# A change to a kernel

A Trainium2 kernel in raw Bass. Each change is traced through the code before it is run; then its result is given, and at the end why.

## The inputs

From the reference program:

~~~python
D_MODEL = 1024
BATCH = 1
SEQ = 512
DEPTH = 2
DEC_BATCH = 8
DEC_SEQ = 8
PAST_LEN = 2048
PAGE_SIZE = 128
MIX = D_MODEL
N_MIXERS = 4
GROUP_W = MIX // N_MIXERS
HEAD_DIM = 64
HEADS = GROUP_W // HEAD_DIM
CHUNK = 128
ROPE_BASE = 10000.0
FORGET_BIAS = 3.0
MOE_GROUPS = 4
EXPERTS_PER_GROUP = 4
N_EXPERTS = MOE_GROUPS * EXPERTS_PER_GROUP
TOP_K_IN_GROUP = 2
D_EXPERT = D_MODEL // 4
ALPHA = (2 * DEPTH) ** 0.25
BETA = (8 * DEPTH) ** -0.25
LN_EPS = 1e-5
RMS_EPS = 1e-6
COL_NAMES = ('a_u', 'a_v', 'b_q', 'b_k', 'b_v', 'b_g', 'c_q', 'c_k', 'c_v', 'c_o', 'c_i', 'c_f', 'd_q', 'd_k', 'd_v', 'd_f')
COL_WIDTHS = (GROUP_W,) * 10 + (HEADS, HEADS) + (GROUP_W,) * 3 + (HEADS,)
D_IN = sum(COL_WIDTHS)
VALUE_COLS = ('b_v', 'c_v', 'd_v')
kernel_name = 'hymba_style_hybrid_decoder_step'
~~~

The reference program's inputs, by name, type and shape:

~~~text
x_prompt: float32 [1, 512, 1024]
x_sample: float32 [8, 8, 1024]
cache_k: float32 [2, 160, 128, 4, 64]
cache_v: float32 [2, 160, 128, 4, 64]
cache_logf: float32 [2, 160, 128, 4]
page_table: int32 [8, 16]
state_ret: float32 [2, 8, 4, 64, 64]
state_mlstm_c: float32 [2, 8, 4, 64, 64]
state_mlstm_n: float32 [2, 8, 4, 64]
state_mlstm_m: float32 [2, 8, 4]
w_in: float32 [2, 1024, 3340]
b_in: float32 [2, 3340]
w_s: float32 [2, 4, 128, 128]
b_s: float32 [2, 4, 128]
g_mix: float32 [2, 1024]
w_out: float32 [2, 1024, 1024]
ln1_g: float32 [2, 1024]
ln1_b: float32 [2, 1024]
w_rg: float32 [2, 1024, 4]
b_rg: float32 [2, 4]
w_re: float32 [2, 4, 1024, 4]
b_re: float32 [2, 4, 4]
w1: float32 [2, 16, 1024, 256]
w3: float32 [2, 16, 1024, 256]
w2: float32 [2, 16, 256, 1024]
ln2_g: float32 [2, 1024]
ln2_b: float32 [2, 1024]
~~~

## The kernel

This version passes the check below. Parts that the changes do not touch are left out, as marked.

~~~python
import numpy as np
from contextlib import ExitStack
import concourse.bass as bass
from concourse import mybir
from concourse.alu_op_type import AluOpType as ALU
F32 = mybir.dt.float32
U32 = mybir.dt.uint32
I32 = mybir.dt.int32
ACT = mybir.ActivationFunctionType
AX = mybir.AxisListType
P = 128
D_MODEL = 1024
SEQ = 512
DEPTH = 2
DEC_BATCH = 8
DEC_SEQ = 8
PAST_LEN = 2048
PAGE_SIZE = 128
N_PAGES = PAST_LEN // PAGE_SIZE
N_POOL = (5 * DEC_BATCH * N_PAGES) // 4
HEADS = 4
HD = 64
GW = HEADS * HD
PAIRS = HEADS // 2
EXPERTS = 16
GROUPS = 4
D_EXPERT = D_MODEL // 4
ALPHA = (2 * DEPTH) ** 0.25
LN_EPS = 1e-5
RMS_EPS = 1e-6
SCALE = HD ** -0.5
KD = D_MODEL // P
NT = SEQ // P + 1
NP = NT - 1
NS = DEC_BATCH * DEC_SEQ
TOK = SEQ + NS
TOP_K = 2
BLOCK = P
MORE = TOP_K * TOK // (BLOCK + 1)
MORE_PER_EXPERT = -(-TOK // BLOCK) - 1
N_BLOCKS = EXPERTS + MORE
assert MORE % 2 == 0
KPP = PAST_LEN // P
RPP = PAGE_SIZE // KPP
BP = DEC_BATCH // 2
NEG = -1e30
RESET = -3e38
# ... lines 48 to 53 left out
D_IN = _at
SLAB = 512
N_SLABS = -(-D_IN // SLAB)
MERGED = ("a_u", "b_q", "c_q", "d_q")
def make_tables():
# ... lines 59 to 67 left out
    def put(name, a):
        a = np.asarray(a, np.float64)
        a = a.reshape(a.shape[0], -1)
        full = np.zeros((P, a.shape[1]), f)
        full[:a.shape[0]] = a.astype(f)
        parts.append((name, full))
# ... lines 74 to 112 left out
    put("c_dec_s", np.tile(np.exp(log_g * DEC_SEQ), (P, 1)))
# ... lines 114 to 121 left out
    put("rank", np.tile(np.arange(GROUPS, 0, -1), (P, 1)))
    put("before", s < t)
    e = np.arange(EXPERTS)
    put("first_row", np.tile(e * BLOCK, (P, 1)))
    put("more_row", np.tile(EXPERTS * BLOCK - BLOCK - e * BLOCK, (P, 1)))
    put("count", np.tile(np.arange(MORE), (P, 1)))
    put("experts", np.tile(e, (P, 1)))
# ... lines 129 to 133 left out
TABLE_COLS, TABLES = make_tables()
class Due:
    def __init__(self):
        self.n = {}
    def __call__(self, sem, k=1):
        self.n[sem.name] = self.n.get(sem.name, 0) + k
        return self.n[sem.name]
def b3(ap, n):
    return ap.unsqueeze(2).to_broadcast([ap.shape[0], ap.shape[1], n])
def rep(ap, n):
    return ap.unsqueeze(1).to_broadcast([ap.shape[0], n, ap.shape[1]])
def decoder(nc, d):
    ctx = ExitStack()
    with ctx:
        def sb(name, shape, dt=F32):
            return ctx.enter_context(nc.sbuf_tensor(name, shape, dt))
        signals = []
        def sig(name):
            s = ctx.enter_context(nc.semaphore(name))
            signals.append(s)
            return s
        tab = sb("tab", [P, TABLES.shape[1]])
        def T(name, n=P):
            at, w = TABLE_COLS[name]
            return tab[0:n, at:at + w]
# ... lines 159 to 163 left out
        vbuf = sb("vbuf", [P, KPP * GW])
# ... lines 165 to 180 left out
        xd = nc.dram_tensor("expert_in", (N_BLOCKS * BLOCK, D_MODEL), F32, kind="Internal").ap()
        yd = nc.dram_tensor("expert_out", (N_BLOCKS * BLOCK, D_MODEL), F32, kind="Internal").ap()
        ps = ctx.enter_context(nc.psum_tensor("ps", [P, 8, SLAB], F32))
        zt = z[:, :].rearrange("p (t c) -> p t c", t=NT)
        xTv = xT[:, :].rearrange("p (k n) -> p k n", k=KD)
        def Z(t, name, n=P, w=GW):
            c = COLS[name]
            return zt[0:n, t, c:c + w]
        def Zall(name, w=GW):
            c = COLS[name]
            return zt[:, :, c:c + w]
        cut = [0]
        def stat(w):
            cut[0] += w
            assert cut[0] <= 600, cut[0]
            return small[:, cut[0] - w:cut[0]]
        def carve(tensor, start, *dims):
            n = int(np.prod(dims))
            v = tensor[:, start:start + n]
            if len(dims) == 2:
                v = v.rearrange("p (a b) -> p a b", b=dims[1])
            if len(dims) == 3:
                v = v.rearrange("p (a b c) -> p a b c", b=dims[1], c=dims[2])
            return v
# ... lines 205 to 232 left out
        NK = KPP + 1
        HQ = HEADS * DEC_SEQ
# ... lines 235 to 253 left out
        yg = carve(z, 0, NT, TOP_K, D_MODEL)
        moe_small = carve(z, 10240, 2000)
        r_at = [0]
        def rview(*dims):
            n = int(np.prod(dims))
            r_at[0] += n
            assert r_at[0] <= 2000
            return carve(moe_small, r_at[0] - n, *dims)
        r_gm, r_gw, r_v1, r_v2, r_vd, r_ex, r_w1, r_w2, r_m = [rview(NT) for _ in range(9)]
        r_goh, r_gd, r_ge, r_el, r_oh1, r_oh2, r_e2l = [rview(NT, 4) for _ in range(7)]
        r_t16 = rview(NT, GROUPS, 4)
        r_hot = [rview(NT, EXPERTS) for _ in range(TOP_K)]
        r_pick = rview(NT, EXPERTS)
        r_pos, r_row = rview(NT, EXPERTS), rview(NT, EXPERTS)
        r_tot, r_nb, r_cum, r_more = [rview(EXPERTS) for _ in range(4)]
        r_owner3 = rview(MORE, EXPERTS)
        r_plan = rview(N_BLOCKS + 1)
        r_even = rview(MORE // 2)
        r_rowf = rview(NT, TOP_K)
        w13 = [ring[:, s, :].rearrange("p (w k f) -> p w k f", w=2, k=KD) for s in range(2)]
        w2 = [ring[:, 2, s * 2048:(s + 1) * 2048].rearrange("p (f n) -> p f n", f=2) for s in range(2)]
        slab = [ring[:, s, :].rearrange("p (k n) -> p k n", k=KD) for s in range(3)]
        CACHE_STEPS = 8 * (DEC_BATCH + 1)
        MT, BC, NEW = 260, 388, 420
        CU = HEADS * (HD + 1)
        rows = [P] * NP + [NS]
        tiles = range(NT)
        s_tab = ctx.enter_context(nc.semaphore("tables_loaded"))
        s_x0 = ctx.enter_context(nc.semaphore("tokens_loaded"))
        s_zero = ctx.enter_context(nc.semaphore("tails_zeroed"))
        s_idx = ctx.enter_context(nc.semaphore("rows_numbered"))
        s_fill = ctx.enter_context(nc.semaphore("expert_in_filled"))
        with nc.Block() as block:
            @block.sync
            def _(sp):
                sp.dma_start(tab[:, :], d["tables"]).then_inc(s_tab, 16)
                for i in range(N_PAGES):
                    sp.dma_start(pages[i * RPP:(i + 1) * RPP, :],
                                 d["page_table"][:, i:i + 1].rearrange("b o -> o b").to_broadcast([RPP, DEC_BATCH]),
                                 allow_slow_non_contiguous=True).then_inc(s_tab, 16)
                sp.dma_start(x[:, 0:NP, :], d["x_prompt"].rearrange("o (t p) n -> p (o t) n", p=P)).then_inc(s_x0, 16)
                sp.dma_start(x[0:NS, NP, :], d["x_sample"].rearrange("b s n -> (b s) n")).then_inc(s_x0, 16)
                sp.wait_ge(s_zero, 1)
                sp.wait_ge(s_x0, 32)
            @block.vector
            def _(dve):
                dve.memset(zero[:, :], 0.0).then_inc(s_zero, 1)
                dve.memset(x[NS:P, NP, :], 0.0)
                dve.memset(zt[NS:P, NP, :], 0.0)
                dve.wait_ge(s_tab, 16 * (1 + N_PAGES))
                dve.tensor_scalar(idx_f[:, :], pages[:, :], float(RPP), T("sub_row"), ALU.mult, ALU.add).then_inc(s_idx, 1)
# ... lines 305 to 325 left out
        chain_v = sig("chain_v")
# ... lines 327 to 397 left out
        e_ym = sig("e_ym")
        e_tot = sig("e_tot")
        rms_s = sig("rms_s")
        rms_r = sig("rms_r")
        merged = sig("merged")
        m_ps = sig("m_ps")
        m_sb = sig("m_sb")
        wout_in = sig("wout_in")
        o_ps = sig("o_ps")
        o_var = sig("o_var")
        o_rstd = sig("o_rstd")
        ln_n = sig("ln_n")
        ln_par = sig("ln_par")
        h_ps = sig("h_ps")
        sil_sb = sig("sil_sb")
        y_ps = sig("y_ps")
        w13_in0 = sig("w13_in0")
        w13_in1 = sig("w13_in1")
        w2_in0 = sig("w2_in0")
        w2_in1 = sig("w2_in1")
        r_ps = sig("r_ps")
        r_w = sig("r_w")
        r_exp = sig("r_exp")
        r_lg = sig("r_lg")
        r_e2 = sig("r_e2")
# ... lines 423 to 426 left out
        y_init = sig("y_init")
        y_free = sig("y_free")
        r_picked = sig("r_picked")
        r_pos_ps = sig("r_pos_ps")
# ... lines 431 to 440 left out
        k_in = [ctx.enter_context(nc.semaphore(f"k_gathered{i}")) for i in range(2)]
        v_in = ctx.enter_context(nc.semaphore("v_gathered"))
        l_in = ctx.enter_context(nc.semaphore("logf_gathered"))
        x_sent = ctx.enter_context(nc.semaphore("tokens_sent"))
        y_back = [ctx.enter_context(nc.semaphore(f"outputs_back{t}")) for t in range(NT)]
# ... lines 446 to 480 left out
        def v4(ap):
            return ap.rearrange("p t (h e) -> p t h e", h=HEADS)
        def th(ap, a=NT):
            return ap.rearrange("p (t h) -> p t h", t=a)
        def over_e(ap4, n=HD):
            return ap4.unsqueeze(3).to_broadcast([*ap4.shape, n])
        def heads(ap, w=HD):
            return ap.rearrange("p (h e) -> p h e", e=w)
        def by_par(ap):
            return ap.rearrange("p (b a) e -> p a b e", a=2)
        with nc.Fori(0, DEPTH) as layer:
            L = bass.ds(layer, 1)
            with nc.Block() as block:
                @block.sync
                def _(sp):
                    sp.dma_start(vbuf[:, 0:D_IN], d["b_in"][L, :].to_broadcast([P, D_IN])).then_inc(bias_in, 16)
                    w_in_l = d["w_in"][L].rearrange("o (k p) c -> p (o k) c", p=P)
                    w_slab = (w_slab0, w_slab1, w_slab2)
                    def load_slab(g):
                        w = min(SLAB, D_IN - g * SLAB)
                        sp.dma_start(slab[g % 3][:, :, 0:w], w_in_l[:, :, g * SLAB:g * SLAB + w]).then_inc(w_slab[g % 3], 16)
                    for g in range(3):
                        load_slab(g)
                    with sp.If(layer < 1):
                        for rows_d in (xd, yd):
                            sp.dma_start(rows_d.rearrange("(p a) (c n) -> p (a c) n", p=P, n=P),
                                         zero[:, :].unsqueeze(1).to_broadcast([P, N_BLOCKS * D_MODEL // P, P])).then_inc(s_fill, 16)
                    ws_l = d["w_s"][L].rearrange("o h t s -> t (o h) s")
                    bs_l = d["b_s"][L].rearrange("o h t -> t (o h)")
# ... lines 510 to 533 left out
                    for i, name in enumerate(("ln1_g", "ln1_b", "ln2_g", "ln2_b")):
                        sp.dma_start(vbuf[:, i * D_MODEL:(i + 1) * D_MODEL],
                                     d[name][L, :].to_broadcast([P, D_MODEL])).then_inc(ln_par, 16)
                    sp.wait_ge(m_ps, 2 * NT)
                    sp.dma_start(wr[:, :, 0:GROUPS], d["w_rg"][L].rearrange("o (k p) g -> p (o k) g", p=P)).then_inc(r_w, 16)
# ... lines 539 to 545 left out
                    def load_w13(e, s):
                        sp.dma_start(w13[s][:, 0], d["w1"][e].rearrange("o (p k) f -> p (o k) f", p=P)).then_inc(w13_in[s], 16)
                        sp.dma_start(w13[s][:, 1], d["w3"][e].rearrange("o (p k) f -> p (o k) f", p=P)).then_inc(w13_in[s], 16)
                    def load_w2(e, s):
                        sp.dma_start(w2[s], d["w2"][e].rearrange("o (p f) n -> p (o f) n", p=P)).then_inc(w2_in[s], 16)
                    def expert_of(k):
                        return bass.ds(layer * EXPERTS + sp.value_load(plan[0:1, bass.ds(k, 1)], min_val=0, max_val=EXPERTS - 1), 1)
# ... lines 553 to 566 left out
                @block.gpsimd
                def _(pool):
                    ck = d["cache_k"].rearrange("l n (a b) h e -> (l n a) (b h e)", b=KPP // 2)
                    cv = d["cache_v"].rearrange("l n (a b) h e -> (l n a) (b h e)", b=KPP)
                    cl = d["cache_logf"].rearrange("l n (a b) h -> (l n a) (b h)", b=KPP)
                    def gather(to, table, b, sem):
                        pool.indirect_dma_start(to, None, table, bass.IndirectOffsetOnAxis(idx_u[:, b:b + 1], 0)).then_inc(sem, 16)
                    pool.wait_ge(idx_set, 2)
                    def gather_keys(b, half):
                        w = KPP * GW // 2
                        pool.indirect_dma_start(kbuf[:, half * w:(half + 1) * w], None, ck,
                                                bass.IndirectOffsetOnAxis(idx_k[:, half, b:b + 1], 0)).then_inc(k_in[half], 16)
                    for half in range(2):
                        gather_keys(0, half)
                    pool.wait_ge(z_sb, NT * N_SLABS)
                    gather(vbuf[:, :], cv, 0, v_in)
                    for b in range(DEC_BATCH):
                        gather(lfg[:, b, :, :].rearrange("p a b -> p (a b)"), cl, b, l_in)
                    for b in range(DEC_BATCH):
                        if b < DEC_BATCH - 1:
                            for half in range(2):
                                pool.wait_ge(e_kps, 8 * b + 4 * (half + 1))
                                gather_keys(b + 1, half)
                        if b > 0:
                            pool.wait_ge(e_pv, b)
                            gather(vbuf[:, :], cv, b, v_in)
                    pool.wait_ge(s_fill, 32)
                    pool.wait_ge(planned, 1)
                    for t in tiles:
                        n = rows[t]
                        for c in range(TOP_K):
                            pool.indirect_dma_start(xd, bass.IndirectOffsetOnAxis(rows_u[0:n, t, c:c + 1], 0), x[0:n, t, :], None).then_inc(x_sent, 16)
                    pool.wait_ge(y_stored, 1)
                    for t in tiles:
                        n = rows[t]
                        for c in range(TOP_K):
                            pool.indirect_dma_start(yg[0:n, t, c, :], None, yd, bass.IndirectOffsetOnAxis(rows_u[0:n, t, c:c + 1], 0)).then_inc(y_back[t], 16)
                @block.scalar
                def _(act):
                    due = Due()
                    own = Due()
                    def link(ins):
                        ins.then_inc(chain_a, 1)
                        act.wait_ge(chain_a, own(chain_a))
                    def f(out, in_, fn, **kw):
                        return nc.scalar.activation(out, in_, fn, **kw)
                    def rsqrt(out, in_, eps, scale, sem):
                        link(f(out, in_, ACT.Ln, scale=scale, bias=eps))
                        f(out, out, ACT.Exp, scale=-0.5).then_inc(sem, 1)
                    def store(out, in_, **kw):
                        act.dma_start(out, in_, **kw).then_inc(stored, 16)
                        own(stored, 16)
                    for i in range(2 * NT):
                        t, hf = i // 2, i % 2
                        act.wait_ge(xT_ps, i + 1)
                        f(xTv[:, 4 * hf:4 * hf + 4, t * P:t * P + rows[t]], ps[:, 4 + i % 3, 0:4 * rows[t]].rearrange("p (k n) -> p k n", k=4),
                          ACT.Copy).then_inc(xT_sb, 1)
                    act.wait_ge(z_sb, NT * 1)
                    f(zt[:, :, 0:2 * GW], zt[:, :, 0:2 * GW], ACT.Gelu_apprx_tanh).then_inc(gelu_done, 1)
# ... lines 626 to 641 left out
                    link(f(fe, fa, ACT.Exp))
                    f(fe, fe, ACT.Ln, bias=1.0).then_inc(f_exp, 1)
                    act.wait_ge(f_gates, 1)
                    store(d["logf_prompt"][L].rearrange("o a (t p) h -> p (o a t) h", p=P), th(lf)[:, 0:NP, HEADS:])
                    store(d["logf_sample"][L].rearrange("o b t h -> (o b t) h"), th(lf)[0:NS, NP, HEADS:])
                    act.wait_ge(e_T, 1)
                    f(kTn, ps[:, 0, 2 * NS:4 * NS].rearrange("p (a n) -> p a n", a=2), ACT.Copy).then_inc(e_Tsb, 1)
                    def copy_scores(r):
                        act.wait_ge(e_row, 2 * r + 2)
                        if r >= 2:
                            act.wait_ge(e_s, r - 1)
                        f(srow[r % 2][0:HQ], ps[0:HQ, 1, :], ACT.Copy).then_inc(e_rsb, 1)
                    def cache_step(u):
                        i, g = u // 8, u % 8
                        if i < DEC_BATCH:
                            act.wait_ge(e_kps, u + 1)
                            if u >= 2:
                                act.wait_ge(e_row, u - 1)
                            f(kTs[u % 2], ps[:, 0, :], ACT.Copy).then_inc(e_ksb, 1)
                            if g in (2, 4, 6):
                                copy_scores(4 * i + g // 2 - 1)
                        if g == 6 and i > 0:
                            act.wait_ge(e_xs, i)
                            if i > 2:
                                act.wait_ge(e_pv, i - 2)
                            f(pp[(i - 1) % 2], xs[(i - 1) % 2], ACT.Exp).then_inc(e_p, 1)
                        if g == 7 and i < DEC_BATCH:
                            copy_scores(4 * i + 3)
                    steps = iter(range(CACHE_STEPS))
                    def cache_steps(n):
                        for _ in range(n):
                            cache_step(next(steps))
                    for t in tiles:
                        n = rows[t]
                        act.wait_ge(b_T, t + 1)
                        src = ps[:, 4, 0:4 * n].rearrange("p (a n) -> p a n", a=4)
                        f(qkT[:, 0:2, 0:n], src[:, 0:2], ACT.Copy).then_inc(b_Tsb, 1)
                        f(qkT[:, 2:4, 0:n], src[:, 2:4], ACT.Copy, scale=SCALE).then_inc(b_Tsb, 1)
                        cache_steps(3 if t < NP else 3 + HEADS)
                        if t == NP - 1:
# ... lines 682 to 689 left out
                    for t in tiles:
                        n = rows[t]
                        act.wait_ge(c_T, t + 1)
                        src = ps[:, 4, 0:4 * n].rearrange("p (a n) -> p a n", a=4)
                        f(qkT[:, 0:2, 0:n], src[:, 0:2], ACT.Copy).then_inc(c_Tsb, 1)
                        f(qkT[:, 2:4, 0:n], src[:, 2:4], ACT.Copy, scale=SCALE).then_inc(c_Tsb, 1)
                        if t > 0:
                            act.wait_ge(c_up, t)
                        else:
                            act.wait_ge(c_free, 1)
                        f(vx[0:n, :, 0:HD], heads(Z(t, "c_v", n)), ACT.Copy).then_inc(c_vx, 1)
                        cache_steps(1)
                        act.wait_ge(c_t, t + 1)
                        for h in range(HEADS):
                            c = t * HEADS + h
                            f(wexp[0:n, h, 0:n], wexp[0:n, h, 0:n], ACT.Exp, bias=gi[0:n, c:c + 1]).then_inc(c_w, 1)
                        cache_steps(2)
                        act.wait_ge(c_mt, t + 1)
                        f(we[0:n], wx[0:n], ACT.Exp).then_inc(c_exps, 1)
                        act.wait_ge(c_gin, t + 1)
                        f(ge[0:n], gx[0:n], ACT.Exp).then_inc(c_gs, 1)
                        cache_steps(3 if t < NP else 2 + HEADS)
                        if t == NP - 1:
# ... lines 713 to 728 left out
                    for t in range(NP):
                        act.wait_ge(d_T, t + 1)
                        src = ps[:, 4 + 2 * (t % 2), :].rearrange("p (a n) -> p a n", a=4)
                        f(qTa[:, :, t * P:(t + 1) * P], src[:, 0:2], ACT.Copy, scale=SCALE).then_inc(d_Tsb, 1)
                        f(kTa[:, :, t * P:(t + 1) * P], src[:, 2:4], ACT.Copy).then_inc(d_Tsb, 1)
                        if t % 2:
                            cache_steps(1)
                    cache_steps(1)
                    act.wait_ge(rs_out, 16 * DEC_BATCH)
                    for m in range(NP * HEADS + 1):
# ... lines 739 to 743 left out
                        if m > 0:
                            w = (m - 1) // HEADS + 1
                            act.wait_ge(d_pT, m)
                            f(pT[(m - 1) % 2][:, 0:w, :], ps[:, 5, 0:w * P].rearrange("p (a n) -> p a n", n=P),
                              ACT.Copy).then_inc(d_pTsb, 1)
                        if m < NP * HEADS:
                            cache_steps(1)
# ... lines 751 to 753 left out
                    for at in (slice(0, 3 * NT * HEADS), slice(3 * NT * HEADS, 4 * NT * HEADS)):
                        act.wait_ge(rms_s, due(rms_s))
                        rsqrt(n_sum[:, at], n_sum[:, at], T("rms_eps"), 1.0 / HD, rms_r)
                    def layer_norm(t):
                        n = rows[t]
                        act.wait_ge(o_var, due(o_var))
                        rsqrt(lnr[0:n, 0:1], lnmv[0:n, 1:2], T("ln_eps", n), 1.0, o_rstd)
                    for i in range(2 * NT):
# ... lines 762 to 765 left out
                        f(xTv[:, 4 * hf:4 * hf + 4, t * P:t * P + rows[t]], ps[:, 4 + i % 3, 0:4 * rows[t]].rearrange("p (k n) -> p k n", k=4),
                          ACT.Copy).then_inc(xT_sb, 1)
                    act.wait_ge(r_lg, 1)
                    f(r_ge, r_gd, ACT.Exp).then_inc(r_exp, 1)
                    act.wait_ge(r_e2, 1)
                    f(r_ex, r_vd, ACT.Exp).then_inc(r_e2x, 1)
                    act.wait_ge(planned, 1)
                    last_pair = act.value_load(plan[0:1, N_BLOCKS:N_BLOCKS + 1], min_val=EXPERTS // 2 - 1, max_val=N_BLOCKS // 2 - 1)
                    act.wait_ge(x_sent, layer * (16 * NT * TOP_K) + 16 * NT * TOP_K)
                    xg_in, y_out = (xg_in0, xg_in1), (y_out0, y_out1)
                    def load_block(k, s):
                        act.dma_start(xg[s], xd[bass.ds(k * BLOCK, BLOCK), :]).then_inc(xg_in[s], 16)
                    def turn_block(k2, s):
                        for hf in range(2):
                            act.wait_ge(xgT_ps, k2 + (hf + 1))
                            f(xgT[s][:, 4 * hf:4 * hf + 4, :], ps[:, hf, :].rearrange("p (k n) -> p k n", k=4), ACT.Copy).then_inc(xgT_sb, 1)
                    def act_block(i, k, s, more, turn):
                        if more:
                            load_block(k + 2, s)
                        act.wait_ge(h_ps, k + 1)
                        f(sil[s], ps[:, 2 + s, 0:2 * BLOCK], ACT.Silu).then_inc(sil_sb, 1)
                        if turn:
                            turn_block(k * 2 + 2, 1 - s)
                        act.wait_ge(y_ps, k + 1)
                        act.wait_ge(y_out[s], i * 16 + 16)
                        f(yo[s][:, SLAB:], ps[:, 5 + 2 * s, :], ACT.Copy).then_inc(y_sb, 1)
                        act.wait_ge(y_sb, k * 2 + 5)
                        act.dma_start(yd[bass.ds(k * BLOCK, BLOCK), :], yo[s]).then_inc(y_out[s], 16)
# ... lines 794 to 798 left out
                    with act.Fori(0, last_pair) as i:
                        act_block(i, i * 2, 0, True, True)
                        act_block(i, i * 2 + 1, 1, True, True)
                    lp = last_pair
                    act_block(lp, lp * 2, 0, False, True)
                    act_block(lp, lp * 2 + 1, 1, False, False)
                    for s in range(2):
                        act.wait_ge(y_out[s], last_pair * 16 + 32)
                    act.sem_inc(y_stored, 1)
                    for t in tiles:
                        f(x[0:rows[t], t, :], x[0:rows[t], t, :], ACT.Copy, scale=ALPHA).then_inc(y_init, 1)
                    for t in tiles:
                        layer_norm(t)
                    act.wait_ge(stored, own(stored, 0))
                @block.vector
                def _(dve):
                    due = Due()
                    own = Due()
                    V = nc.vector
                    def link(ins, sem=None):
                        sem = sem or chain_v
                        ins.then_inc(sem, 1)
                        dve.wait_ge(sem, own(sem))
                    def tt(out, a, b, op):
                        return V.tensor_tensor(out, a, b, op)
# ... lines 824 to 891 left out
                    def sample_queries(name):
                        link(V.tensor_copy(qd2[0:NS].rearrange("p h (r e) -> p h r e", r=2),
                                           heads(Z(NP, name, NS)).unsqueeze(2).to_broadcast([NS, HEADS, 2, HD])), qm_q)
                        dve.wait_ge(qm_ps, due(qm_ps))
                        for bp in range(BP):
                            m = tt(qm[:, bp], ps[:, 4, 0:GW].rearrange("p (h n) -> p h n", h=HEADS),
                                   rep(T("seq_of")[:, bp * NS:(bp + 1) * NS], HEADS), ALU.mult)
                        m.then_inc(qm_sb, 1)
                    def sample_keys(w):
                        for h in range(HEADS):
                            if h > 0:
                                dve.wait_ge(km_used, due(km_used))
                            tt(km[0:NS], rep(kd[0:NS, h * HD:(h + 1) * HD], DEC_BATCH), b3(T("in_seq", NS), HD), ALU.mult).then_inc(km_sb, 1)
                            cache_steps(1)
                        due(km_used)
                        dve.wait_ge(km_used, own(km_used, HEADS))
# ... lines 908 to 923 left out
                    link(m)
                    dve.wait_ge(l_in, layer * (16 * DEC_BATCH) + 16 * DEC_BATCH)
                    link(V.tensor_reduce(sufp.rearrange("p (b h) -> p b h", h=HEADS), lfg.rearrange("p b k h -> p b h k"), AX.X, ALU.add), e_tot)
                    dve.wait_ge(e_cumps, 1)
# ... lines 928 to 930 left out
                    def finish_sequence(i):
                        dve.wait_ge(e_pv, i + 1)
                        link(V.reciprocal(prec[0:HQ, 0:1], ps[0:HQ, 3, GW:GW + 1]))
                        V.scalar_tensor_tensor(ym[0:HQ, i], ps[0:HQ, 3, 0:GW], prec[0:HQ, 0:1], T("own_head", HQ), ALU.mult, ALU.mult).then_inc(e_ym, 1)
                    def cache_step(u):
# ... lines 936 to 938 left out
                        X = xs[i % 2]
                        if g == 0:
# ... lines 941 to 944 left out
                            S = ps[:, 2, :].rearrange("p (k h t) -> p (k h) t", h=HEADS, t=DEC_SEQ)
# ... lines 946 to 963 left out
                    def cache_steps(n):
                        for _ in range(n):
                            cache_step(next(steps))
# ... lines 967 to 1082 left out
                    def d_finish(c):
                        dve.wait_ge(d_o, HEADS * (c + 1))
                        dve.wait_ge(d_exp, HEADS * (c + 1))
                        at = slice(c * HEADS, (c + 1) * HEADS)
                        link(V.reciprocal(drec[:, at], rsum[:, at]))
                        tt(heads(Z(c, "d_q")), heads(ps[:, 7, 0:GW]), b3(drec[:, at], HD), ALU.mult).then_inc(d_y, 1)
# ... lines 1089 to 1114 left out
                    def head_norm(a):
                        y = v4(Zall(MERGED[a]))
                        link(tt(y, y, over_e(th(n_sum[:, a * NT * HEADS:(a + 1) * NT * HEADS])), ALU.mult))
# ... lines 1118 to 1131 left out
                    for i in range(2 * NT):
# ... lines 1133 to 1135 left out
                        tt(xTv[:, 4 * hf:4 * hf + 4, t * P:t * P + n], ps[:, 4 + i % 4, 0:4 * n].rearrange("p (k n) -> p k n", k=4),
                           b3(gmix[:, 4 * hf:4 * hf + 4], n), ALU.mult).then_inc(m_sb, 1)
                    def layer_norm(t, gcol_, src):
                        n = rows[t]
                        X = src[0:n, t, :]
                        for hf in range(2):
                            m = V.bn_stats(lnst[0:n, 6 * hf:6 * hf + 6], X[:, hf * 512:hf * 512 + 512])
                        link(m)
                        link(V.bn_aggr(lnmv[0:n, :], lnst[0:n, :]), o_var)
                        dve.wait_ge(o_rstd, due(o_rstd))
                        link(V.tensor_scalar(X, X, lnmv[0:n, 0:1], lnr[0:n, 0:1], ALU.subtract, ALU.mult))
                        g = gcol_ * D_MODEL
                        link(tt(X, X, vbuf[0:n, g:g + D_MODEL], ALU.mult))
                        link(tt(x[0:n, t, :], X, vbuf[0:n, g + D_MODEL:g + 2 * D_MODEL], ALU.add), ln_n)
# ... lines 1150 to 1161 left out
                    NR = GROUPS + EXPERTS
                    tt(rt[:, 0:NP, :], ps[:, 7, 0:NP * NR].rearrange("p (t c) -> p t c", t=NP), rep(br, NP), ALU.add)
                    link(tt(rt[0:NS, NP, :], ps[0:NS, 7, NP * NR:NT * NR], br[0:NS], ALU.add))
                    def first_max(v, vmax, hot):
                        link(V.tensor_reduce(vmax, v, AX.X, ALU.max))
                        link(tt(hot, v, over(vmax), ALU.is_equal))
                        link(tt(hot, hot, rank, ALU.mult))
                        link(V.tensor_reduce(r_m, hot, AX.X, ALU.max))
                        link(tt(hot, hot, over(r_m), ALU.is_equal))
                    def over(v):
                        return b3(v, 4)
# ... lines 1173 to 1187 left out
                    link(V.tensor_scalar(r_w1, r_ex, 1.0, None, ALU.add))
                    link(V.reciprocal(r_w1, r_w1))
                    link(tt(r_w1, r_w1, r_gw, ALU.mult))
                    link(tt(r_w2, r_w1, r_ex, ALU.mult))
                    for hot, oh in zip(r_hot, (r_oh1, r_oh2)):
                        m = tt(hot.rearrange("p t (g e) -> p t g e", g=GROUPS), r_goh.unsqueeze(3).to_broadcast([P, NT, GROUPS, 4]),
                               oh.unsqueeze(2).to_broadcast([P, NT, GROUPS, 4]), ALU.mult)
                    link(m)
                    link(tt(r_pick, r_hot[0], r_hot[1], ALU.add), r_picked)
                    dve.wait_ge(r_pos_ps, 1)
                    V.memset(r_pos[:, NP:NT, :], 0.0)
                    V.tensor_copy(r_pos[:, 0:NP, :], ps[:, 1, 0:NP * EXPERTS].rearrange("p (t e) -> p t e", t=NP))
                    link(V.tensor_copy(r_tot, ps[:, 1, NT * EXPERTS:(NT + 1) * EXPERTS]))
                    V.tensor_copy(r_pos[0:NS, NP, :], ps[0:NS, 1, NP * EXPERTS:NT * EXPERTS])
                    link(V.tensor_scalar(r_nb, r_tot, float(BLOCK), None, ALU.is_gt))
                    for c in range(2, MORE_PER_EXPERT + 1):
                        link(V.scalar_tensor_tensor(r_nb, r_tot, float(c * BLOCK), r_nb, ALU.is_gt, ALU.add))
                    link(V.tensor_tensor_scan(r_cum, T("ones")[:, 0:EXPERTS], r_nb, 0.0, ALU.mult, ALU.add))
                    V.tensor_copy(r_plan[:, 0:EXPERTS], T("experts"))
                    link(tt(r_owner3, rep(r_cum, MORE), b3(T("count"), EXPERTS), ALU.is_le))
                    link(V.tensor_reduce(r_plan[:, EXPERTS:N_BLOCKS], r_owner3, AX.X, ALU.add))
                    V.tensor_scalar(r_plan[:, EXPERTS:N_BLOCKS], r_plan[:, EXPERTS:N_BLOCKS], float(EXPERTS - 1), None, ALU.min)
                    link(tt(r_even, r_cum[:, EXPERTS - 1:EXPERTS].to_broadcast([P, MORE // 2]), T("count")[:, 0:MORE:2], ALU.is_gt))
                    link(V.tensor_reduce(r_plan[:, N_BLOCKS:], r_even, AX.X, ALU.add))
                    link(V.tensor_scalar(r_plan[:, N_BLOCKS:], r_plan[:, N_BLOCKS:], float(EXPERTS // 2 - 1), None, ALU.add))
                    V.tensor_copy(plan[:, :], r_plan[0:1, :])
# ... lines 1214 to 1222 left out
                    dve.wait_ge(planned, 1)
                    last_pair = dve.value_load(plan[0:1, N_BLOCKS:N_BLOCKS + 1], min_val=EXPERTS // 2 - 1, max_val=N_BLOCKS // 2 - 1)
                    def dve_block(k, i, s):
                        dve.wait_ge(sil_sb, k + 1)
                        tt(hT[s].rearrange("p a n -> p (a n)"), sil[s], ps[:, 2 + s, 2 * BLOCK:], ALU.mult).then_inc(hT_sb, 1)
                        dve.wait_ge(y_ps, k + 1)
                        dve.wait_ge((y_out0, y_out1)[s], i * 16 + 16)
                        V.tensor_copy(yo[s][:, 0:SLAB], ps[:, 4 + 2 * s, :]).then_inc(y_sb, 1)
                    dve.sem_inc(y_sb, 3)
                    with dve.Fori(0, last_pair + 1) as i:
                        dve_block(i * 2, i, 0)
                        dve_block(i * 2 + 1, i, 1)
                    for t in tiles:
                        n = rows[t]
                        dve.wait_ge(y_init, t + 1)
                        dve.wait_ge(y_back[t], layer * (16 * TOP_K) + 16 * TOP_K)
                        for c, w in enumerate((r_w1, r_w2)):
                            link(V.scalar_tensor_tensor(x[0:n, t, :], yg[0:n, t, c, :], w[0:n, t:t + 1], x[0:n, t, :], ALU.mult, ALU.add))
                        layer_norm(t, 2, x)
                @block.tensor
                def _(pe):
                    due = Due()
                    mm = nc.tensor.matmul
                    tr = nc.tensor.transpose
                    idn = T("ident")
                    def turn_x(t, base):
                        n = rows[t]
                        for hf in range(2):
                            i = 2 * t + hf
                            if i >= 3:
                                pe.wait_ge(xT_sb, base + i - 2)
                            for k in range(4):
                                c = (4 * hf + k) * P
                                m = tr(ps[:, 4 + i % 3, k * n:(k + 1) * n], x[0:n, t, c:c + P], idn[0:n, 0:n])
                            m.then_inc(xT_ps, 1)
# ... lines 1258 to 1293 left out
                    def turn_qk(t, q, k, bank, sem):
                        n = rows[t]
                        for a, name in enumerate((q, q, k, k)):
                            c = COLS[name] + a % 2 * P
                            m = tr(ps[:, bank, a * n:(a + 1) * n], zt[0:n, t, c:c + P], idn[0:n, 0:n])
                        m.then_inc(sem, 1)
                    def scores(t, sem):
                        n = rows[t]
                        for pair in range(PAIRS):
                            for par in range(2):
                                at = slice(par * HD, (par + 1) * HD)
                                m = mm(ps[0:n, 6 + par, pair * n:(pair + 1) * n], qkT[at, 2 + pair, 0:n], qkT[at, pair, 0:n], start=True, stop=True)
                        m.then_inc(sem, 1)
                    def sample_queries():
                        pe.wait_ge(qm_q, due(qm_q))
                        for h in range(HEADS):
                            m = tr(ps[:, 4, h * NS:(h + 1) * NS], qd2[0:NS, h, :], idn[0:NS, 0:NS])
                        m.then_inc(qm_ps, 1)
# ... lines 1312 to 1328 left out
                    def sample_update(w, val, place):
                        for h in range(HEADS):
                            pe.wait_ge(km_sb, due(km_sb))
                            for bp in range(BP):
                                m = mm(place(bp, h), km[0:NS, 2 * bp:2 * bp + 2, :].rearrange("p a b -> p (a b)"), val(h), start=True, stop=True)
                            m.then_inc(km_used, 1)
                            cache_steps(1)
# ... lines 1336 to 1350 left out
                    def cache_scores(u):
                        r, pair = u // 2, u % 2
                        pe.wait_ge(e_ksb, u + 1)
                        if pair == 0 and r >= 1:
                            pe.wait_ge(e_rsb, r)
                        mm(ps[0:HQ, 1, :], qz[:, pair, r // 4, :], kTs[u % 2], start=(pair == 0), stop=(pair == 1)).then_inc(e_row, 1)
                    def turn_scores(r):
                        pe.wait_ge(e_rsb, r + 1)
                        if r % 4 == 0 and r > 0:
                            pe.wait_ge(e_pm, r // 4)
                        for a in range(4):
                            k = r % 4 * 4 + a
                            m = tr(ps[:, 2, k * HQ:(k + 1) * HQ], srow[r % 2][0:HQ, a * P:(a + 1) * P], idn[0:HQ, 0:HQ])
                        m.then_inc(e_s, 1)
                    def cache_values(j):
                        pe.wait_ge(v_in, layer * (16 * DEC_BATCH) + 16 * (j + 1))
                        pe.wait_ge(e_p, j + 1)
                        for k in range(KPP):
                            mm(ps[0:HQ, 3, 0:GW], pp[j % 2][:, k, :], vv[:, k, :], start=(k == 0), stop=False)
                        c = COLS["d_v"]
                        mm(ps[0:HQ, 3, 0:GW], pp[j % 2][0:NS, KPP, :], zt[0:NS, NP, c:c + GW], start=False, stop=True)
                        pe.wait_ge(e_lf, j + 1)
                        mm(ps[0:HQ, 3, GW:GW + 1], ptot, T("ones")[:, 0:1], start=True, stop=True).then_inc(e_pv, 1)
# ... lines 1374 to 1410 left out
                    def cache_steps(n):
                        for _ in range(n):
                            cache_step(next(steps))
# ... lines 1414 to 1437 left out
                    for t in tiles:
                        n = rows[t]
                        W = HD + 1
# ... lines 1441 to 1479 left out
                    for h in range(HEADS):
                        pe.wait_ge(d_dg, h + 1)
                        if h >= 2:
                            pe.wait_ge(d_ncr, h - 1)
                        mm(ps[:, 5 + 2 * (h % 2), :], T("ones"), dg[h % 2].rearrange("p a b -> p (a b)"), start=True, stop=True).then_inc(d_row, 1)
                    pe.wait_ge(d_Tsb, 2 * NP)
                    def logits(m_):
                        c, h = m_ // HEADS, m_ % HEADS
                        w = (c + 1) * P
                        at = slice(h % 2 * HD, (h % 2 + 1) * HD)
                        if m_ >= 2:
                            pe.wait_ge(d_lgx, m_ - 1)
                        mm(ps[:, 4 + 2 * (m_ % 2), 0:w], qTa[at, h // 2, c * P:(c + 1) * P], kTa[at, h // 2, 0:w], start=True, stop=False)
                        mm(ps[:, 4 + 2 * (m_ % 2), c * P:w], idn, T("neg_q"), start=False, stop=True).then_inc(d_lg, 1)
                    def values(m_):
                        c, h = m_ // HEADS, m_ % HEADS
                        pe.wait_ge(d_pTsb, m_ + 1)
                        if c >= 1 and h == 0:
                            pe.wait_ge(d_y, c)
                        v = COLS["d_v"] + h * HD
                        for s in range(c + 1):
                            m = mm(ps[:, 7, h * HD:(h + 1) * HD], pT[m_ % 2][:, s, :], zt[:, s, v:v + HD], start=(s == 0), stop=(s == c))
                        m.then_inc(d_o, 1)
# ... lines 1503 to 1523 left out
                    for i in range(2 * NT):
                        t, hf = i % NT, i // NT
                        n = rows[t]
                        if t == 0:
                            pe.wait_ge(merged, hf + 1)
                        if i >= 4:
                            pe.wait_ge(m_sb, i - 3)
# ... lines 1531 to 1537 left out
                    NR = GROUPS + EXPERTS
                    def router(t):
                        n = rows[t]
                        pe.wait_ge(xT_sb, 2 * (NT + t + 1))
                        for k in range(KD):
                            m = mm(ps[0:n, 7, t * NR:(t + 1) * NR], xTv[:, k, t * P:t * P + n], wr[:, k, :], start=(k == 0), stop=(k == KD - 1))
                        m.then_inc(r_ps, 1)
# ... lines 1545 to 1553 left out
                        if t == 1:
                            pe.wait_ge(r_w, 16 * 7)
                        if t >= 1:
                            pe.wait_ge(ln_n, t)
                            turn_x(t - 1, 2 * NT)
                        if t >= 2:
                            router(t - 2)
                    pe.wait_ge(ln_n, NT)
                    turn_x(NP, 2 * NT)
                    router(NP - 1)
                    router(NP)
                    pe.wait_ge(r_picked, 1)
                    for t in tiles:
                        n = rows[t]
                        out = ps[0:n, 1, t * EXPERTS:(t + 1) * EXPERTS]
                        for c in range(t):
                            mm(out, T("ones")[:, 0:n], r_pick[:, c, :], start=(c == 0), stop=False)
                        mm(out, T("before", n)[:, 0:n], r_pick[0:n, t, :], start=(t == 0), stop=True)
                    for t in tiles:
                        m = mm(ps[:, 1, NT * EXPERTS:(NT + 1) * EXPERTS], T("ones", rows[t]), r_pick[0:rows[t], t, :], start=(t == 0), stop=(t == NP))
                    m.then_inc(r_pos_ps, 1)
                    pe.wait_ge(planned, 1)
                    last_pair = pe.value_load(plan[0:1, N_BLOCKS:N_BLOCKS + 1], min_val=EXPERTS // 2 - 1, max_val=N_BLOCKS // 2 - 1)
                    def pe_turn(i, s):
                        pe.wait_ge((xg_in0, xg_in1)[s], i * 16 + 16)
                        for hf in range(2):
                            for k in range(4):
                                m = tr(ps[:, hf, k * P:(k + 1) * P], xg[s][:, 4 * hf + k::KD], idn)
                            m.then_inc(xgT_ps, 1)
                    def pe_h(i, k, s):
                        pe.wait_ge((w13_in0, w13_in1)[s], i * 32 + 32)
                        pe.wait_ge(xgT_sb, k * 2 + 2)
                        for w in range(2):
                            for c in range(2):
                                at = (2 * w + c) * BLOCK
                                for q in range(KD):
                                    m = mm(ps[:, 2 + s, at:at + BLOCK], w13[s][:, w, q, c::2], xgT[s][:, q, :], start=(q == 0), stop=(q == KD - 1))
                        m.then_inc(h_ps, 1)
                    def pe_y(i, k, s):
                        pe.wait_ge((w2_in0, w2_in1)[s], i * 16 + 16)
                        pe.wait_ge(hT_sb, k + 1)
                        pe.wait_ge(y_sb, k * 2 + 1)
                        for hf in range(2):
                            for c in range(2):
                                m = mm(ps[:, 4 + 2 * s + hf, :], hT[s][:, c, :], w2[s][:, c, hf * SLAB:(hf + 1) * SLAB], start=(c == 0), stop=(c == 1))
                        m.then_inc(y_ps, 1)
# ... lines 1600 to 1619 left out
            def _(sp):
                sp.dma_start(d["y_prompt"].rearrange("o (t p) n -> p (o t) n", p=P), x[:, 0:NP, :]).then_inc(s_x0, 16)
                sp.dma_start(d["y_sample"].rearrange("b s n -> (b s) n"), x[0:NS, NP, :]).then_inc(s_x0, 16)
                sp.wait_ge(s_x0, 64)
_INS = ["x_prompt", "x_sample", "cache_k", "cache_v", "cache_logf", "page_table", "state_ret", "state_mlstm_c",
        "state_mlstm_n", "state_mlstm_m", "w_in", "b_in", "w_s", "b_s", "g_mix", "w_out", "ln1_g", "ln1_b",
        "w_rg", "b_rg", "w_re", "b_re", "w1", "w3", "w2", "ln2_g", "ln2_b"]
_KV = (HEADS, HD)
_OUTS = [("y_prompt", (1, SEQ, D_MODEL)), ("y_sample", (DEC_BATCH, DEC_SEQ, D_MODEL)),
# ... lines 1629 to 1636 left out
def kernel(**inputs):
# ... lines 1638 to 1641 left out
    for name in _INS + ["tables"]:
# ... lines 1643 to 1646 left out
        d[name] = nc.dram_tensor("in_" + name, a.shape, mybir.dt.from_np(a.dtype), kind="ExternalInput").ap()
    for name, shape in _OUTS:
        d[name] = nc.dram_tensor("out_" + name, shape, F32, kind="ExternalOutput").ap()
# ... lines 1650 to 1653 left out
~~~

## The check

Each version is built for the chip and then run in the instruction-level simulator with its race detector on. The run must end, and the outputs must be finite and agree with the reference within bounds. A version can fail by a data race, a semaphore race, a deadlock, NaN or inf, wrong values, a read of memory that it has not written, or a refusal by the build. The simulator fills memory that was never written with NaN and refuses most reads of bytes that still belong to an earlier tile. The race detector takes semaphore waits and drains, with what follows from them, as order. Queue order serves between TensorE's matmuls and transposes, except in the row-tile case below; on another engine it does not order a compute instruction's write after an earlier compute instruction's read, whatever the distance. It also counts as data races, when nothing orders them, two engines on one PSUM bank and 32-partition quadrant, reads included; two matmuls from different row tiles of one tiling mode into one bank and quadrant; and two Pool instructions in which different Q7 cores both read or both write the same 16 partitions, the cores being counted from each operand's start partition. A wait on an engine's compute instruction covers its earlier compute instructions. Most reads of SBUF or PSUM bytes last written under another tensor's name are refused, padding included.

## Change 1, to the kernel above

~~~diff
--- before.py
+++ after.py
@@ -265,7 +265,9 @@
         r_hot = [rview(NT, EXPERTS) for _ in range(TOP_K)]
         r_pick = rview(NT, EXPERTS)
         r_pos, r_row = rview(NT, EXPERTS), rview(NT, EXPERTS)
-        r_tot, r_nb, r_cum, r_more = [rview(EXPERTS) for _ in range(4)]
+        r_sums = rview(NT, EXPERTS)
+        r_nb, r_cum, r_more = [rview(EXPERTS) for _ in range(3)]
+        n_stats, n_mv, n_rs = rview(NT, 12), rview(NT, 2), rview(NT, 2)
         r_owner3 = rview(MORE, EXPERTS)
         r_plan = rview(N_BLOCKS + 1)
         r_even = rview(MORE // 2)
@@ -407,6 +409,10 @@
         o_var = sig("o_var")
         o_rstd = sig("o_rstd")
         ln_n = sig("ln_n")
+        n_var = sig("n_var")
+        n_normed = sig("n_normed")
+        n_scaled = sig("n_scaled")
+        n_done = sig("n_done")
         ln_par = sig("ln_par")
         h_ps = sig("h_ps")
         sil_sb = sig("sil_sb")
@@ -601,6 +607,10 @@
                         n = rows[t]
                         for c in range(TOP_K):
                             pool.indirect_dma_start(yg[0:n, t, c, :], None, yd, bass.IndirectOffsetOnAxis(rows_u[0:n, t, c:c + 1], 0)).then_inc(y_back[t], 16)
+                    for t in tiles:
+                        n = rows[t]
+                        pool.wait_ge(n_scaled, t + 1)
+                        pool.tensor_tensor(x[0:n, t, :], x[0:n, t, :], vbuf[0:n, 3 * D_MODEL:4 * D_MODEL], ALU.add).then_inc(n_done, 1)
                 @block.scalar
                 def _(act):
                     due = Due()
@@ -808,7 +818,13 @@
                     for t in tiles:
                         f(x[0:rows[t], t, :], x[0:rows[t], t, :], ACT.Copy, scale=ALPHA).then_inc(y_init, 1)
                     for t in tiles:
-                        layer_norm(t)
+                        n = rows[t]
+                        act.wait_ge(n_var, t + 1)
+                        rstd = n_rs[0:n, t, 0:1]
+                        link(f(rstd, n_mv[0:n, t, 1:2], ACT.Ln, bias=T("ln_eps", n)))
+                        link(f(rstd, rstd, ACT.Exp, scale=-0.5))
+                        link(f(n_rs[0:n, t, 1:2], n_mv[0:n, t, 0:1], ACT.Copy, scale=rstd))
+                        f(x[0:n, t, :], x[0:n, t, :], ACT.Identity, scale=rstd, bias=n_rs[0:n, t, 1:2]).then_inc(n_normed, 1)
                     act.wait_ge(stored, own(stored, 0))
                 @block.vector
                 def _(dve):
@@ -1197,8 +1213,12 @@
                     dve.wait_ge(r_pos_ps, 1)
                     V.memset(r_pos[:, NP:NT, :], 0.0)
                     V.tensor_copy(r_pos[:, 0:NP, :], ps[:, 1, 0:NP * EXPERTS].rearrange("p (t e) -> p t e", t=NP))
-                    link(V.tensor_copy(r_tot, ps[:, 1, NT * EXPERTS:(NT + 1) * EXPERTS]))
-                    V.tensor_copy(r_pos[0:NS, NP, :], ps[0:NS, 1, NP * EXPERTS:NT * EXPERTS])
+                    link(V.tensor_copy(r_sums, ps[:, 1, 2 * P:2 * P + NT * EXPERTS].rearrange("p (t e) -> p t e", t=NT)))
+                    link(V.tensor_copy(r_pos[0:NS, NP, :], ps[0:NS, 1, NP * EXPERTS:NT * EXPERTS]))
+                    for t in range(1, NT):
+                        tt(r_pos[:, t, :], r_pos[:, t, :], r_sums[:, t - 1, :], ALU.add)
+                        link(tt(r_sums[:, t, :], r_sums[:, t, :], r_sums[:, t - 1, :], ALU.add))
+                    r_tot = r_sums[:, NP, :]
                     link(V.tensor_scalar(r_nb, r_tot, float(BLOCK), None, ALU.is_gt))
                     for c in range(2, MORE_PER_EXPERT + 1):
                         link(V.scalar_tensor_tensor(r_nb, r_tot, float(c * BLOCK), r_nb, ALU.is_gt, ALU.add))
@@ -1232,13 +1252,22 @@
                     with dve.Fori(0, last_pair + 1) as i:
                         dve_block(i * 2, i, 0)
                         dve_block(i * 2 + 1, i, 1)
-                    for t in tiles:
-                        n = rows[t]
-                        dve.wait_ge(y_init, t + 1)
-                        dve.wait_ge(y_back[t], layer * (16 * TOP_K) + 16 * TOP_K)
-                        for c, w in enumerate((r_w1, r_w2)):
-                            link(V.scalar_tensor_tensor(x[0:n, t, :], yg[0:n, t, c, :], w[0:n, t:t + 1], x[0:n, t, :], ALU.mult, ALU.add))
-                        layer_norm(t, 2, x)
+                    for t in range(NT + 1):
+                        if t < NT:
+                            n = rows[t]
+                            dve.wait_ge(y_init, t + 1)
+                            dve.wait_ge(y_back[t], layer * (16 * TOP_K) + 16 * TOP_K)
+                            for c, w in enumerate((r_w1, r_w2)):
+                                link(V.scalar_tensor_tensor(x[0:n, t, :], yg[0:n, t, c, :], w[0:n, t:t + 1], x[0:n, t, :], ALU.mult, ALU.add))
+                            for hf in range(2):
+                                m = V.bn_stats(n_stats[0:n, t, 6 * hf:6 * hf + 6], x[0:n, t, hf * 512:hf * 512 + 512])
+                            link(m)
+                            link(V.bn_aggr(n_mv[0:n, t, :], n_stats[0:n, t, :]))
+                            V.tensor_scalar(n_mv[0:n, t, 0:1], n_mv[0:n, t, 0:1], -1.0, None, ALU.mult).then_inc(n_var, 1)
+                        if t > 0:
+                            n = rows[t - 1]
+                            dve.wait_ge(n_normed, t)
+                            tt(x[0:n, t - 1, :], x[0:n, t - 1, :], vbuf[0:n, 2 * D_MODEL:3 * D_MODEL], ALU.mult).then_inc(n_scaled, 1)
                 @block.tensor
                 def _(pe):
                     due = Due()
@@ -1563,15 +1592,11 @@
                     router(NP - 1)
                     router(NP)
                     pe.wait_ge(r_picked, 1)
-                    for t in tiles:
-                        n = rows[t]
-                        out = ps[0:n, 1, t * EXPERTS:(t + 1) * EXPERTS]
-                        for c in range(t):
-                            mm(out, T("ones")[:, 0:n], r_pick[:, c, :], start=(c == 0), stop=False)
-                        mm(out, T("before", n)[:, 0:n], r_pick[0:n, t, :], start=(t == 0), stop=True)
-                    for t in tiles:
-                        m = mm(ps[:, 1, NT * EXPERTS:(NT + 1) * EXPERTS], T("ones", rows[t]), r_pick[0:rows[t], t, :], start=(t == 0), stop=(t == NP))
-                    m.then_inc(r_pos_ps, 1)
+                    W = NP * EXPERTS
+                    mm(ps[:, 1, 0:W], T("before"), r_pick[:, 0:NP, :].rearrange("p t e -> p (t e)"), start=True, stop=True)
+                    mm(ps[0:NS, 1, W:W + EXPERTS], T("before", NS)[:, 0:NS], r_pick[0:NS, NP, :], start=True, stop=True)
+                    mm(ps[:, 1, 2 * P:2 * P + W], T("ones"), r_pick[:, 0:NP, :].rearrange("p t e -> p (t e)"), start=True, stop=True)
+                    mm(ps[:, 1, 2 * P + W:2 * P + W + EXPERTS], T("ones", NS), r_pick[0:NS, NP, :], start=True, stop=True).then_inc(r_pos_ps, 1)
                     pe.wait_ge(planned, 1)
                     last_pair = pe.value_load(plan[0:1, N_BLOCKS:N_BLOCKS + 1], min_val=EXPERTS // 2 - 1, max_val=N_BLOCKS // 2 - 1)
                     def pe_turn(i, s):
~~~

### Trace

1. The hunks, in order.
- H1: `r_tot` is dropped. `r_sums` (NT×16), `n_stats`, `n_mv` and `n_rs` are new views in `moe_small`, which is part of `z`.
- H2: four new signals, `n_var`, `n_normed`, `n_scaled`, `n_done`.
- H3: Pool adds the `ln2_b` columns of `vbuf` to `x` per tile, waits `n_scaled`, increments `n_done`.
- H4: ScalarE's final `layer_norm` becomes Ln, Exp, Copy, Identity on `n_rs`, `n_mv`, `x`; waits `n_var`, increments `n_normed`.
- H5: VectorE builds the prefix sums in `r_pos` and `r_sums` from bank 1.
- H6: VectorE's final loop runs t = 0..5; statistics go to `n_stats` and `n_mv`, and `x` is scaled by `ln2_g`.
- H7: four matmuls into bank 1 replace the accumulation groups.

2. Space (H1). NT = 5, TOK = 576, MORE = 1152 // 129 = 8, N_BLOCKS = 24. The old views take 45 + 140 + 80 + 160 + 80 + 160 + 64 + 128 + 25 + 4 + 10 = 896 columns. The new total is 896 − 16 + 80 + 60 + 10 + 10 = 1040, under 2000. `yg` covers columns 0..10239 of `z` and `moe_small` starts at 10240, so the gathers into `yg` miss the new views. Every view carries the name `z`.

3. Bank 1 (H7). W = 64. The outputs are columns 0..63 on 128 partitions, 64..79 on 64 partitions, 256..319 and 320..335 on 128 partitions. Does a later `start=True` spoil an earlier result? The Trainium skill, "PSUM — Partial Sum Buffer", states that the first-matmul flag clears written-bits and leaves data. Each matmul is a group by itself and nothing accumulates, so all four results stay.

4. Shapes. `T("before")` is [128, 128] against a moving operand [128, 64], where `(t e)` over tiles 0..3 is contiguous in `r_pick`. `T("ones", NS)` is used as `T("ones", rows[t])` was for the sample tile, with 128 output partitions. All operands start at partition 0, and queue order serves between these matmuls. `r_pos_ps` rides on the last. Rows 64..127 of the sample tile of `r_pick` are not read.

5. VectorE reads (H5). After `dve.wait_ge(r_pos_ps, 1)` the copy into `r_sums` reads columns 256..335 on all partitions, all written in step 3. Its link also covers the memset of `r_pos[:, NP:NT, :]` and the first copy. The copy into `r_pos[0:NS, NP, :]` is now linked, so it completes before the loop.

6. The prefix loop. At t = 1, `r_pos[1] += r_sums[0]`, then `r_sums[1] += r_sums[0]` with a link. Both only read `r_sums[0]` and write different tiles. At t = 2 `r_sums[1]` is the linked running sum of tiles 0..1. At t = 4 `r_pos[4]` gains tiles 0..3 and `r_sums[4]` becomes the total. This equals the old sum over `c in range(t)` plus the `before` term. One difference: rows 64..127 of `r_pos[:, 4]` now hold finite counts, not zero. Pool's scatters and gathers read only `rows_u[0:n, ...]` with n = 64. Lines 1214 to 1222, which turn `r_pos` into rows, are left out.

7. Semaphore order at the end of the layer.
- VectorE t = 0 waits `y_init` ≥ 1 and `y_back[0]`, then raises `n_var` to 1.
- ScalarE issues all five `y_init` copies first, then waits `n_var` ≥ 1 and raises `n_normed` to 1.
- VectorE t = 1 raises `n_var` to 2, waits `n_normed` ≥ 1, raises `n_scaled` to 1; Pool then adds tile 0.
- At t = 3, `n_var` reaches 4 and the wait is `n_normed` ≥ 3.
- At t = 5 only the second branch runs: `n_normed` ≥ 5, `n_scaled` reaches 5.
Pool's gathers are all issued before its first `n_scaled` wait, so `y_back` cannot be held by it. Each new semaphore has a single incrementing engine and the waits form no cycle.

8. Accesses to `x[t]`. The ScalarE ALPHA copy precedes VectorE through `y_init`. The negation that raises `n_var` follows the linked adds, `bn_stats` and `bn_aggr`, so ScalarE's Identity write comes after all VectorE reads of that tile. The scale follows `n_normed`, and Pool follows `n_scaled`. The negation reads the mean after the `bn_aggr` link. `n_mv` and `n_rs` have one slot per tile, so VectorE on tile t+1 never overwrites what ScalarE reads for tile t.

9. Values. Ln(var + eps), then Exp with scale −0.5, gives rstd. The Copy gives (−mean)·rstd, and Identity gives x·rstd − mean·rstd, the normalised value. The three links order each read of `n_rs` after its write. Gain is `vbuf` columns 2048..3071 and bias 3072..4095, as in the old `gcol_ = 2`.

10. Operand legality. The Trainium skill, "ScalarE: Activation LUTs", states that scale and bias may each be a per-partition pointer operand, which covers Identity, and Copy with `scale=rstd` and no pointer bias. Pool's `tensor_tensor` has only SBUF fp32 operands. The Ln without `scale` is the old one with scale 1.0.

11. `vbuf` under Pool. Pool's own last gather into `vbuf` is consumed through `v_in`. The load of `ln_par` reaches Pool through the chain: VectorE's first layer norm reads `vbuf` gains earlier, its wait being in left-out lines 1150 to 1161 or before, and `n_scaled` follows later on the same engine with links between.

12. Two consecutive Pool adds. They write `x[:, t]` and `x[:, t+1]`, different bytes, and both read the same `vbuf` columns. Apart from shared bytes, the check counts a race between them only where different Q7 cores both read or both write the same 16 partitions. All operands start at partition 0, so core k holds partitions 16k..16k+15 in both instructions, and for n = 64 as well. The earlier scatters that read `x` are covered by ScalarE's `x_sent` wait, upstream of `n_normed`.

13. Removed waits. The five `o_var`, `o_rstd` and `ln_n` increments of the second norm go, along with ScalarE's matching `due(o_var)` waits. TensorE's printed `ln_n` waits stop at NT, which the first norm supplies.

14. End of the layer. No printed line waits on `n_done`. Pool's last write of `x` must precede the next layer's `turn_x`, the bias load into `vbuf`, the reset of signals and the final store. In the old code `y_ps`-like final increments and the last `x` write had a link on VectorE, whose wait kept that queue until completion. Pool has no such wait. The lines that close the block and reset `signals`, 1600 to 1619, are left out. The diff leaves them alone, and `n_done` is registered through `sig`, so any treatment of `signals` includes it. The printed lines show no unordered pair here.

15. Weighing. Space, bank 1, the prefix sums, the values and the semaphore chain all close on printed lines. The riskiest printed access is Pool's write of `x[0:n, t, :]`, closed on entry by `pool.wait_ge(n_scaled, t + 1)`. Its exit, the `n_done` increment and last write against the end-of-layer code, rests on unseen lines; a semaphore race or data race there is the remaining risk. A builder check on Copy with a pointer scale is a smaller one. The forecast is a pass.

Verdict before the run: it passes the check (chance of passing: 66 in 100).

### Result

The version passed the check.

## Why change 1 passed

A near version failed with a data race:

~~~text
RaceCondition: Single-core race (core 0)
WRITE(z) without proper synchronization with prior op WRITE(z) which is DVE instruction #556, but this WRITE is only synchronized with DVE instructions through #555.
Prior Instruction I-2688 : DVE Memset wait:S[r_pos_ps]>=1 out=[dt.float32@z_set+10809:[[16700, 128], [1, 16]]] mode=Const constant=0 
Current Instruction I-2691 : DVE TensorCopy out=[dt.float32@z_set+10809:[[16700, 64], [1, 16]]] in=[dt.float32@ps_set+576:[[4096, 64], [1, 16]]]  update:S[chain_v]++1
~~~

From that version to this one:

~~~diff
--- before.py
+++ after.py
@@ -1214,5 +1214,5 @@
                     V.memset(r_pos[:, NP:NT, :], 0.0)
                     V.tensor_copy(r_pos[:, 0:NP, :], ps[:, 1, 0:NP * EXPERTS].rearrange("p (t e) -> p t e", t=NP))
-                    V.tensor_copy(r_sums, ps[:, 1, 2 * P:2 * P + NT * EXPERTS].rearrange("p (t e) -> p t e", t=NT))
+                    link(V.tensor_copy(r_sums, ps[:, 1, 2 * P:2 * P + NT * EXPERTS].rearrange("p (t e) -> p t e", t=NT)))
                     link(V.tensor_copy(r_pos[0:NS, NP, :], ps[0:NS, 1, NP * EXPERTS:NT * EXPERTS]))
                     for t in range(1, NT):
~~~

The weakest place is the sample tile of `r_pos`, which VectorE writes twice between the `r_pos_ps` wait and the loop: `V.memset(r_pos[:, NP:NT, :], 0.0)` on 128 partitions, then `V.tensor_copy(r_pos[0:NS, NP, :], ...)` on 64 of them. The memset carries no increment of its own. In the kernel before the change, `link(V.tensor_copy(r_tot, ...))` stood between the two writes. The change removes that line and keeps its role in `link(V.tensor_copy(r_sums, ...))`.

The deciding rule comes from the check's text: a wait on an engine's compute instruction covers its earlier compute instructions. The wait on `chain_v` after the `r_sums` copy therefore covers the memset.

The near version lacks that link, and the message names this pair. I-2688 is the Memset, with the wait `r_pos_ps` ≥ 1, 128 partitions and 16 columns at `z_set+10809`. I-2691 is the TensorCopy of 64 partitions and 16 columns to the same offset, read from `ps_set+576`, which is 512 + 64: bank 1, column `NP * EXPERTS`. The offset recounts: 10240 + 45 + 140 + 80 + 160 + 80 + 64 = 10809. The link on I-2691 itself waits only after it is issued, so nothing separated it from the memset. By the message, queue order alone does not order these two VectorE writes. The effect on a chip is not run.

The trace in hindsight. The forecast was right. Step 5 decided it: the link on the `r_sums` copy "also covers the memset", the pair that the near version's message names. One clause of step 14 is wrong: `y_ps` is incremented by TensorE with `m.then_inc(y_ps, 1)` and has no link on VectorE; the linked final increment there was `ln_n`, on the last write of `x`. Step 2's totals recount to 896 and 1040, and step 7's semaphore values hold. Steps 6, 11, 13 and 14 rested in part on left-out lines. The pass settles, for the check only, the two doubts of step 15: the build accepts Copy with `scale=rstd`, and Pool's last write of `x` and the `n_done` increment raise no race at the end of the layer. The lines that order them are not printed.

To carry over. When a change replaces or moves a linked instruction on VectorE, list the unlinked neighbours that its wait also covered. A memset followed by a copy into the same bytes needs a wait or an explicit drain between the two; a link on the copy itself comes too late.
